# A change to a kernel

A Trainium2 kernel in Tile. Each change is traced through the code before it is run; then its result is given, and at the end why.

## The inputs

From the reference program:

~~~python
D_MODEL = 2048
BATCH = 1
SEQ = 256
DEPTH = 1
CHUNK = 64
Q_BLOCK = 128
ATT_HEADS = 4
ATT_HEAD_DIM = 128
ATT_V_DIM = 2 * ATT_HEAD_DIM
ATT_WIDTH = ATT_HEADS * ATT_V_DIM
ROPE_THETA = 10000.0
CONV_CH = D_MODEL - ATT_WIDTH
CONV_WIDTH = 31
QK_COLS = ATT_HEADS * 2 * ATT_HEAD_DIM
IN_COLS = 2 * QK_COLS + ATT_WIDTH + 2 * CONV_CH
MIX_WIDTH = ATT_WIDTH + CONV_CH
FFN_HIDDEN = int(math.ceil(8 * D_MODEL / 3 / 256) * 256)
EPS = 1e-6
LN_EPS = 1e-5
kernel_name = "hybrid_diffattn_conformerconv_block"
_drawn_inputs = setup_inputs
def setup_inputs(seed: int = 0) -> dict:
    key = jax.random.key(seed)
    ks = jax.random.split(key, 20)
    f32 = jnp.float32
    L = DEPTH
    d = ATT_HEAD_DIM
    nrm = lambda k, shape, s: jax.random.normal(k, shape, f32) * s
    return {
        "x": jax.random.normal(ks[0], (BATCH, SEQ, D_MODEL), f32),
        "norm1_g": 1.0 + nrm(ks[1], (L, D_MODEL), 0.02),
        "w_in": nrm(ks[2], (L, D_MODEL, IN_COLS), D_MODEL ** -0.5),
        "q_norm_g": 1.0 + nrm(ks[3], (L, d), 0.02),
        "k_norm_g": 1.0 + nrm(ks[4], (L, d), 0.02),
        "lambda_q1": nrm(ks[5], (L, d), 0.1),
        "lambda_k1": nrm(ks[6], (L, d), 0.1),
        "lambda_q2": nrm(ks[7], (L, d), 0.1),
        "lambda_k2": nrm(ks[8], (L, d), 0.1),
        "subln_g": 1.0 + nrm(ks[9], (L, ATT_V_DIM), 0.02),
        "conv_w": nrm(ks[10], (L, CONV_WIDTH, 1, CONV_CH), CONV_WIDTH ** -0.5),
        "conv_b": nrm(ks[11], (L, CONV_CH), 0.02),
        "conv_ln_g": 1.0 + nrm(ks[12], (L, CONV_CH), 0.02),
        "conv_ln_b": nrm(ks[13], (L, CONV_CH), 0.02),
        "w_out": nrm(ks[14], (L, MIX_WIDTH, D_MODEL), MIX_WIDTH ** -0.5),
        "norm2_g": 1.0 + nrm(ks[15], (L, D_MODEL), 0.02),
        "w_gate": nrm(ks[16], (L, D_MODEL, FFN_HIDDEN), D_MODEL ** -0.5),
        "w_up": nrm(ks[17], (L, D_MODEL, FFN_HIDDEN), D_MODEL ** -0.5),
        "w_down": nrm(ks[18], (L, FFN_HIDDEN, D_MODEL), FFN_HIDDEN ** -0.5),
    }
def setup_inputs(seed=0):
    import zlib
    import numpy as np
    out = dict(_drawn_inputs(seed))
    spreads = {}
    factors = {'norm1_g': 2.857,
     'q_norm_g': 5.88,
     'k_norm_g': 5.66,
     'lambda_k2': 3.823,
     'subln_g': 5.333,
     'conv_b': 3.369,
     'conv_ln_g': 6.362,
     'conv_ln_b': 7.004,
     'norm2_g': 4.373}
    for name, (base, spread) in spreads.items():
        noise = np.random.default_rng([zlib.crc32(name.encode()), seed]).standard_normal(out[name].shape)
        drawn = base * np.exp(spread * noise) if base else spread * noise
        out[name] = __import__('jax').numpy.asarray(drawn.astype(out[name].dtype))
    for name, factor in factors.items():
        out[name] = (out[name] * factor).astype(out[name].dtype)
    return out
~~~

## The kernel

This version passes the check below. Lines that stand in the diff are not repeated here, as marked.

~~~python
import math
from collections import deque
from contextlib import ExitStack
import numpy as np
import concourse.bass as bass
import concourse.tile as tile
from concourse import mybir
from concourse.masks import make_identity
from concourse._compat import with_exitstack
F32 = mybir.dt.float32
F32R = mybir.dt.float32r
AF = mybir.ActivationFunctionType
ALU = mybir.AluOpType
AX = mybir.AxisListType
P = 128
D = 2048
S = 256
NM = S // P
CHUNK = 64
H = 4
DH = 128
E = 2 * DH
CC = 1024
NCT = CC // P
W = 31
FF = 5632
KD = D // P
N = 512
EPS = 1e-6
LN_EPS = 1e-5
LAMBDA_INIT = 0.8 - 0.6 * math.exp(0.0)
# ... lines 32 to 40 stand in the diff
    ang = np.arange(S, dtype=np.float32)[:, None] * inv[None, :].astype(np.float32)
    c, s = np.cos(ang), np.sin(ang)
    return np.ascontiguousarray(
        np.stack([np.concatenate([c, c], -1), np.concatenate([-s, s], -1)], 1).astype(np.float32)
    )
@with_exitstack
def tile_block(
    ctx: ExitStack,
    tc: tile.TileContext,
    x, norm1_g, w_in, q_norm_g, k_norm_g, lambda_q1, lambda_k1, lambda_q2, lambda_k2,
    subln_g, conv_w, conv_b, conv_ln_g, conv_ln_b, w_out, norm2_g, w_gate, w_up, w_down,
    rope, out,
):
    nc = tc.nc
    PSUM = bass.MemoryType.PSUM
    act, dve, pool, pe, sp = nc.scalar, nc.vector, nc.gpsimd, nc.tensor, nc.sync
    const = ctx.enter_context(tc.tile_pool(name="const", bufs=1))
    lhs = ctx.enter_context(tc.tile_pool(name="lhs", bufs=KD))
    wp = ctx.enter_context(tc.tile_pool(name="wp", bufs=4))
    small = ctx.enter_context(tc.tile_pool(name="small", bufs=4))
    prestack = ExitStack()
    pre = prestack.enter_context(tc.tile_pool(name="pre", bufs=2))
# ... lines 63 to 71 stand in the diff
    pool.memset(neghalf, -0.5)
    NR = KD + KD + 2 + 3 * NCT
    rows = const.tile([NR, P], F32, tag="rows", name="rows")
    r0 = 0
    at = {}
    for key, src, n in (
        ("g1", norm1_g, KD), ("g2", norm2_g, KD), ("sg", subln_g, 2),
        ("cb", conv_b, NCT), ("lg", conv_ln_g, NCT), ("lb", conv_ln_b, NCT),
    ):
        act.dma_start(out=rows[r0 : r0 + n, :], in_=src.rearrange("o (k p) -> (o k) p", p=P))
        at[key] = r0
        r0 += n
    cols = const.tile([P, NR], F32, tag="cols", name="cols")
    ps = aux_ps.tile([P, N], F32, tag="aux", name="ps_cols")
    pe.transpose(ps[:, :NR], rows, ident[:NR, :NR])
    act.copy(cols, ps[:, :NR])
    def col(key, k):
        return cols[:, at[key] + k : at[key] + k + 1]
    cw = const.tile([P, NCT, W], F32, tag="cw", name="cw")
    gcs = {}
    neg_lam = const.tile([P, 1], F32, tag="neg_lam", name="neg_lam")
    def late_constants():
        cw_rows = [pre.tile([W, N], F32, tag="va", name="cw_rows") for _ in range(CC // N)]
        for i in range(CC // N):
            pool.dma_start(out=cw_rows[i], in_=conv_w.rearrange("o w i c -> (o w i) c")[:, i * N : (i + 1) * N])
        rt = [pre.tile([P, 2, DH], F32, tag="pr", name="rt") for _ in range(NM)]
        gb = pre.tile([P, 2, DH], F32, tag="p1", name="gb")
        lamv = pre.tile([P, 4, DH], F32, tag="vb", name="lamv")
        for m in range(NM):
            pool.dma_start(out=rt[m], in_=rope[m * P : (m + 1) * P])
        for i, g in enumerate((q_norm_g, k_norm_g)):
            pool.dma_start(out=gb[:, i, :], in_=g.partition_broadcast(P).rearrange("p o d -> p (o d)"))
        for i, v in enumerate((lambda_q1, lambda_k1, lambda_q2, lambda_k2)):
            pool.dma_start(out=lamv[:, i, :], in_=v.partition_broadcast(P).rearrange("p o d -> p (o d)"))
        pw = aux_ps.tile([P, N], F32, tag="aux", name="ps_cw")
        for ct in range(NCT):
            pe.transpose(pw[:, ct * W : (ct + 1) * W], cw_rows[ct * P // N][:, ct * P % N : ct * P % N + P], ident[:W, :W])
        act.copy(cw.rearrange("p c w -> p (c w)"), pw[:, : NCT * W])
        pool.tensor_scalar(cols[:, at["sg"] : at["sg"] + 2], cols[:, at["sg"] : at["sg"] + 2],
                           1.0 - LAMBDA_INIT, 0.0, ALU.mult, ALU.add)
        pool.tensor_scalar(gb[:, 0, :], gb[:, 0, :], 1.0 / math.sqrt(DH), 0.0, ALU.mult, ALU.add)
        for i, key in enumerate("qk"):
            for m in range(NM):
                t = const.tile([P, 2, DH], F32, tag=f"gcs{key}{m}", name=f"gcs{key}{m}")
                pool.tensor_tensor(t[:, 0, :], rt[m][:, 0, :], gb[:, i, :], ALU.mult)
                hd = DH // 2
                pool.tensor_tensor(t[:, 1, :hd], rt[m][:, 1, :hd], gb[:, i, hd:], ALU.mult)
                pool.tensor_tensor(t[:, 1, hd:], rt[m][:, 1, hd:], gb[:, i, :hd], ALU.mult)
                gcs[key, m] = t
        lp = pre.tile([P, 2, DH], F32, tag="wt", name="lp")
        for i in range(2):
            pool.tensor_tensor(lp[:, i, :], lamv[:, 2 * i, :], lamv[:, 2 * i + 1, :], ALU.mult)
        ls = const.tile([P, 2], F32, tag="ls", name="ls")
        dve.tensor_reduce(ls, lp, AX.X, ALU.add)
        le = const.tile([P, 2], F32, tag="le", name="le")
        act.activation(le, ls, AF.Exp)
        pool.tensor_tensor(neg_lam, le[:, 1:2], le[:, 0:1], ALU.subtract)
        pool.tensor_scalar(neg_lam, neg_lam, 1.0, -LAMBDA_INIT, ALU.mult, ALU.add)
    def rsqrt_mean(dst, ss, n, eps):
        k = dst.shape[-1]
        t = small.tile([P, 8], F32, tag="rsq", name="rsq")
        pool.tensor_scalar(t[:, :k], ss, 1.0 / n, eps, ALU.mult, ALU.add)
        pool.tensor_tensor(dst, t[:, :k], neghalf[:, :k], ALU.pow)
    def lhs_pair(pfx, k):
        hi = lhs.tile([P, S], F32R, tag="lhi", name=f"{pfx}hi{k}")
        lo = lhs.tile([P, S], F32R, tag="llo", name=f"{pfx}lo{k}")
        return hi, lo
    def split_scaled(pair, src, scale):
# ... lines 140 to 172 stand in the diff
        ks = list(ks)
        bkey = bkey if bkey is not None else ("b", len(chunks))
        for i in range(0, len(ks), NK):
            part = ks[i : i + NK]
# ... lines 177 to 260 stand in the diff
        if k == 0:
            dve.tensor_scalar(y[:, ct, :], src, wk, col("cb", ct), ALU.mult, ALU.add)
# ... lines 263 to 285 stand in the diff
            r = small.tile([P, 1], F32, tag="lnr", name="lnr")
            rsqrt_mean(r, mv[:, 1:2], 1.0, LN_EPS)
# ... lines 288 to 304 stand in the diff
                    lo = pre.tile([P, S], F32R, tag="mclo", name=f"mclo{ct}", bufs=NCT)
# ... lines 306 to 321 stand in the diff
                square_sum(ps[m][:, j * DH : (j + 1) * DH], ss[:, j : j + 1], scale=rstd1[m])
# ... lines 323 to 331 stand in the diff
            hd = DH // 2
            bc = lambda ap, n: ap.unsqueeze(1).to_broadcast([P, G, n])
            dve.tensor_tensor(t1, qn, bc(tab[:, 0, :], DH), ALU.mult)
# ... lines 335 to 348 stand in the diff
            for c in range(2):
# ... lines 350 to 355 stand in the diff
            pr = pre.tile([P, 2, S], F32, tag="pr", name="pr")
            sm = small.tile([P, 2], F32, tag="sm", name="sm")
# ... lines 358 to 372 stand in the diff
        pe.transpose(pt[:, 2, :], wts[1][:, P:], ident)
# ... lines 374 to 395 stand in the diff
                pe.transpose(pt[:, e, m * P : (m + 1) * P], atts[m][:, e * P : (e + 1) * P], ident)
        for e in range(2):
# ... lines 398 to 407 stand in the diff
    def out_done(n, ps):
# ... lines 409 to 414 stand in the diff
            for m in range(NM):
# ... lines 416 to 442 stand in the diff
                for m in range(NM):
                    c = (2 * t + i) * P
                    pe.transpose(pt[:, i, m * P : (m + 1) * P], aa[m][:, c : c + P], ident)
            hi = fp.tile([P, 2, S], F32R, tag="ahi", name="ahi", bufs=FGROUPS[0] * 2)
            lo = fp.tile([P, 2, S], F32R, tag="alo", name="alo", bufs=FGROUPS[0] * 2)
            act.copy(hi, pt)
# ... lines 449 to 483 stand in the diff
            block(w_gate, j * N, range(KD), fh, silu_done)
            block(w_up, j * N, range(KD), fh, lambda ps, j=j: up_done(j, ps))
# ... lines 486 to 498 stand in the diff
    "lambda_k2", "subln_g", "conv_w", "conv_b", "conv_ln_g", "conv_ln_b", "w_out", "norm2_g",
    "w_gate", "w_up", "w_down",
]
_FLAT = {"x": (S, D), "w_in": (D, 5120), "w_out": (D, D), "w_gate": (D, FF), "w_up": (D, FF), "w_down": (FF, D)}
def kernel(**inputs):
    import concourse.bacc as _bacc
    from concourse.bass_utils import run_bass_kernel_spmd as _run
    nc = _bacc.Bacc("TRN2", target_bir_lowering=False, num_devices=1)
    arrays, args = {}, []
    given = {name: np.asarray(inputs[name]) for name in _INS}
    given["rope"] = rope_constants()
    for name, a in given.items():
        a = np.ascontiguousarray(a.reshape(_FLAT.get(name, a.shape)))
# ... lines 512 to 518 stand in the diff
~~~

## The check

Each version is built for the chip and then run in the instruction-level simulator with its race detector on. The run must end, and the outputs must be finite and agree with the reference within bounds. A version can fail by a data race, a semaphore race, a deadlock, NaN or inf, wrong values, a read of memory that it has not written, or a refusal by the build. The simulator fills memory that was never written with NaN and refuses most reads of bytes that still belong to an earlier tile. Tile gives a tile its slot at its first write; tiles of one tag take their slots in the order in which the code first writes them, while other ready work may be reordered; a deadlock over slots is found when the kernel is built.

## Change 1, to the kernel above

~~~diff
--- before.py
+++ after.py
@@ -32,9 +32,13 @@
 THETA = 10000.0
 MASKED = -3.0e38
 NK = 2
+DEBUG = 1
 AHEAD = 3
-KTILE_US = 1.28
-TAP_US = 0.337
+RAW_BUFS = 5
+HL_BUFS = 4
+KTILE_US = 1.29
+TAP_US = 0.396
+LO_US = 0.568
 FGROUPS = (6, 5)
 def rope_constants():
     inv = np.float32(THETA) ** (-np.arange(0, DH, 2, dtype=np.float32) / np.float32(DH))
@@ -63,9 +67,6 @@
     acc_ps = ctx.enter_context(tc.tile_pool(name="acc", bufs=4, space=PSUM))
     aux_ps = ctx.enter_context(tc.tile_pool(name="aux", bufs=4, space=PSUM))
     h = [const.tile([P, D], F32, tag=f"h{m}", name=f"h{m}") for m in range(NM)]
-    def load_x(c):
-        for m in range(NM):
-            sp.dma_start(out=h[m][:, c * N : (c + 1) * N], in_=x[m * P : (m + 1) * P, c * N : (c + 1) * N])
     ident = const.tile([P, P], F32, tag="ident", name="ident")
     make_identity(nc, ident)
     neghalf = const.tile([P, 8], F32, tag="neghalf", name="neghalf")
@@ -94,7 +95,7 @@
         cw_rows = [pre.tile([W, N], F32, tag="va", name="cw_rows") for _ in range(CC // N)]
         for i in range(CC // N):
             pool.dma_start(out=cw_rows[i], in_=conv_w.rearrange("o w i c -> (o w i) c")[:, i * N : (i + 1) * N])
-        rt = [pre.tile([P, 2, DH], F32, tag="pr", name="rt") for _ in range(NM)]
+        rt = [pre.tile([P, 2, DH], F32, tag="pr", name="rt", bufs=4) for _ in range(NM)]
         gb = pre.tile([P, 2, DH], F32, tag="p1", name="gb")
         lamv = pre.tile([P, 4, DH], F32, tag="vb", name="lamv")
         for m in range(NM):
@@ -140,33 +141,23 @@
         hi, lo = pair
         act.activation(hi, src, AF.Copy, scale=scale)
         dve.scalar_tensor_tensor(lo, src, scale, hi.bitcast(F32), ALU.mult, ALU.subtract)
+    running = []
+    def start(gen):
+        running.append(gen)
+    def resume():
+        for g in list(running):
+            if next(g, StopIteration) is StopIteration:
+                running.remove(g)
     side = deque()
     credit = [0.0]
     def spend(us):
         credit[0] -= us
     def run_side():
-        credit[0] = min(credit[0] + NK * KTILE_US, NK * KTILE_US)
+        credit[0] = min(credit[0] + KTILE_US, KTILE_US)
         while side and credit[0] > 0:
             us, fn = side.popleft()
             spend(us)
             fn()
-    def drain_side():
-        print('left', len(side))
-        while side:
-            side.popleft()[1]()
-    def split_chunk(w, k0, nk, c0):
-        raw = wp.tile([P, NK, N], F32, tag="raw", name="raw", bufs=5)
-        parts = [(c0, N)] if isinstance(c0, int) else c0
-        o = 0
-        for c, n in parts:
-            sp.dma_start(out=raw[:, :nk, o : o + n],
-                         in_=w[k0 * P : (k0 + nk) * P, c : c + n].rearrange("(k p) n -> p k n", p=P))
-            o += n
-        hi = wp.tile([P, NK, N], F32R, tag="whi", name="whi")
-        lo = wp.tile([P, NK, N], F32R, tag="wlo", name="wlo")
-        act.copy(hi[:, :nk, :], raw[:, :nk, :])
-        dve.tensor_tensor(lo[:, :nk, :], raw[:, :nk, :], hi[:, :nk, :].bitcast(F32), ALU.subtract)
-        return hi, lo
     chunks = []
     before = {}
     def block(w, c0, ks, xs, done=None, bkey=None, first=True, last=True):
@@ -177,84 +168,119 @@
             end = i + NK >= len(ks)
             chunks.append(dict(w=w, k0=part[0], nk=len(part), c0=c0, xs=xs, bkey=bkey,
                                first=first and i == 0, last=last and end, done=done if end else None))
+    def split_chunk(w, k0, nk, c0, **_):
+        raw = wp.tile([P, NK, N], F32, tag="raw", name="raw", bufs=RAW_BUFS)
+        parts = [(c0, N)] if isinstance(c0, int) else c0
+        o = 0
+        for c, n in parts:
+            sp.dma_start(out=raw[:, :nk, o : o + n],
+                         in_=w[k0 * P : (k0 + nk) * P, c : c + n].rearrange("(k p) n -> p k n", p=P))
+            o += n
+        hi = wp.tile([P, NK, N], F32R, tag="whi", name="whi", bufs=HL_BUFS)
+        lo = wp.tile([P, NK, N], F32R, tag="wlo", name="wlo", bufs=HL_BUFS)
+        act.copy(hi[:, :nk, :], raw[:, :nk, :])
+        dve.tensor_tensor(lo[:, :nk, :], raw[:, :nk, :], hi[:, :nk, :].bitcast(F32), ALU.subtract)
+        spend(LO_US * nk)
+        return hi, lo
+    def operand(xs, k):
+        while (pair := xs(k)) is None:
+            if DEBUG: print("late", k, len(side))
+            while side:
+                side.popleft()[1]()
+            resume()
+        return pair
     accs = {}
+    def multiply(c, hi, lo):
+        key = c["bkey"]
+        if c["first"]:
+            accs[key] = [acc_ps.tile([P, N], F32, tag="acc", name="acc") for _ in range(NM)]
+        ps = accs[key]
+        for j in range(c["nk"]):
+            xhi, xlo = operand(c["xs"], c["k0"] + j)
+            st = c["first"] and j == 0
+            en = c["last"] and j == c["nk"] - 1
+            for m in range(NM):
+                ms = slice(m * P, (m + 1) * P)
+                pe.matmul(ps[m], xhi[:, ms], hi[:, j, :], start=st, stop=False)
+                pe.matmul(ps[m], xhi[:, ms], lo[:, j, :], start=False, stop=False)
+                pe.matmul(ps[m], xlo[:, ms], hi[:, j, :], start=False, stop=en)
+            resume()
+            run_side()
+        if c["done"]:
+            start(c["done"](ps))
     def run_chunks():
         ready = deque()
         n = len(chunks)
-        for i in range(n + AHEAD):
-            if i in before:
-                before[i]()
-            if i < n:
-                c = chunks[i]
-                ready.append(split_chunk(c["w"], c["k0"], c["nk"], c["c0"]))
-            if i < AHEAD:
-                continue
-            c = chunks[i - AHEAD]
-            hi, lo = ready.popleft()
-            key = c["bkey"]
-            if c["first"]:
-                accs[key] = [acc_ps.tile([P, N], F32, tag="acc", name="acc") for _ in range(NM)]
-            ps = accs[key]
-            for j in range(c["nk"]):
-                xhi, xlo = c["xs"](c["k0"] + j)
-                for m in range(NM):
-                    ms = slice(m * P, (m + 1) * P)
-                    st = c["first"] and j == 0
-                    en = c["last"] and j == c["nk"] - 1
-                    pe.matmul(ps[m], xhi[:, ms], hi[:, j, :], start=st, stop=False)
-                    pe.matmul(ps[m], xhi[:, ms], lo[:, j, :], start=False, stop=False)
-                    pe.matmul(ps[m], xlo[:, ms], hi[:, j, :], start=False, stop=en)
-            if c["done"]:
-                c["done"](ps)
-            spend(NK * 0.6)
-            run_side()
+        i = 0
+        for t in range(n):
+            while i < min(n, t + 1 + lead(t)):
+                if i in before:
+                    before[i]()
+                ready.append(split_chunk(**chunks[i]))
+                i += 1
+            multiply(chunks[t], *ready.popleft())
+        while running:
+            resume()
     xT = {}
     rstd1 = [const.tile([P, 1], F32, tag=f"rstd1_{m}", name=f"rstd1_{m}") for m in range(NM)]
-    ss1 = [small.tile([P, D // N], F32, tag=f"ss1_{m}", name=f"ss1_{m}", bufs=1) for m in range(NM)]
+    ss1 = [small.tile([P, KD // NK], F32, tag=f"ss1_{m}", name=f"ss1_{m}", bufs=1) for m in range(NM)]
     def square_sum(src, accum, **kw):
         junk = pre.tile([P, N], F32, tag="junk", name="junk", bufs=1)
         act.activation(junk[:, : src.shape[-1]], src, AF.Square, accum_out=accum, **kw)
+    def x_load(c):
+        cs = slice(c * NK * P, (c + 1) * NK * P)
+        for m in range(NM):
+            sp.dma_start(out=h[m][:, cs], in_=x[m * P : (m + 1) * P, cs])
     def x_chunk(c):
-        load_x(c)
-        for k in range(c * N // P, (c + 1) * N // P):
+        for k in range(c * NK, (c + 1) * NK):
             ps = aux_ps.tile([P, N], F32, tag="aux", name="ps_x")
             for m in range(NM):
                 pe.transpose(ps[:, m * P : (m + 1) * P], h[m][:, k * P : (k + 1) * P], ident)
             xT[k] = lhs_pair("x", k)
             split_scaled(xT[k], ps[:, :S], col("g1", k))
-        for m in range(NM):
-            square_sum(h[m][:, c * N : (c + 1) * N], ss1[m][:, c : c + 1])
-    def x_norm():
+    def x_squares():
+        for c in range(KD // NK):
+            while len(xT) < (c + 1) * NK:
+                yield
+            for m in range(NM):
+                square_sum(h[m][:, c * NK * P : (c + 1) * NK * P], ss1[m][:, c : c + 1])
+            yield
         for m in range(NM):
             ss = small.tile([P, 1], F32, tag="ss1", name="ss1")
             dve.tensor_reduce(ss, ss1[m], AX.X, ALU.add)
             rsqrt_mean(rstd1[m], ss, D, EPS)
     NB = N // P
+    HN = N // 2
     upad = [pre.tile([P, NB, S + W - 1], F32, tag=f"upad{b}", name=f"upad{b}", bufs=1) for b in range(CC // N)]
     for b in range(CC // N):
         pool.memset(upad[b][:, :, : W - 1], 0.0)
     y = pre.tile([P, NCT, S], F32, tag="y", name="y", bufs=1)
-    HN = N // 2
     def glu_done(b, ps):
+        yield
+        sig = []
+        for m in range(NM):
+            sig.append(pre.tile([P, HN], F32, tag="p1", name="sig"))
+            act.activation(sig[m], ps[m][:, :HN], AF.Sigmoid, scale=rstd1[m])
+        yield
         us = []
         for m in range(NM):
-            sig = pre.tile([P, HN], F32, tag="sig", name="sig")
-            act.activation(sig, ps[m][:, :HN], AF.Sigmoid, scale=rstd1[m])
-            u = pre.tile([P, HN], F32, tag="u", name="u")
-            dve.scalar_tensor_tensor(u, ps[m][:, HN:], rstd1[m], sig, ALU.mult, ALU.mult)
+            u = pre.tile([P, HN], F32, tag="wt", name="u")
+            dve.scalar_tensor_tensor(u, ps[m][:, HN:], rstd1[m], sig[m], ALU.mult, ALU.mult)
             us.append(u)
+        spend(0.7)
+        yield
         pt = aux_ps.tile([P, 2, S], F32, tag="aux", name="ps_u")
         for j in range(2):
             for m in range(NM):
                 pe.transpose(pt[:, j, m * P : (m + 1) * P], us[m][:, j * P : (j + 1) * P], ident)
         c0 = 2 * b
         act.copy(upad[c0 // NB][:, c0 % NB : c0 % NB + 2, W - 1 :], pt)
-        spend(0.7)
+        yield
         for k in range(W):
             for ct in (c0, c0 + 1):
                 side.append((TAP_US, lambda k=k, ct=ct: tap(k, ct)))
         if b % 2:
-            side.append((1.2, lambda: conv_back(b // 2)))
+            side.append((0.0, lambda: start(conv_back(b // 2))))
     def tap(k, ct):
         src = upad[ct // NB][:, ct % NB, k : k + S]
         wk = cw[:, ct, k : k + 1]
@@ -263,23 +289,27 @@
         else:
             dve.scalar_tensor_tensor(y[:, ct, :], src, wk, y[:, ct, :], ALU.mult, ALU.add)
     ytok = {}
-    stats = {}
-    def conv_back(b):
-        for m in range(NM):
-            pt = aux_ps.tile([P, N], F32, tag="aux", name="ps_y")
-            for i in range(N // P):
-                pe.transpose(pt[:, i * P : (i + 1) * P], y[:, b * (N // P) + i, m * P : (m + 1) * P], ident)
-            if m not in stats:
-                stats[m] = pre.tile([P, 2, dve.BN_STATS_DIM], F32, tag=f"stats{m}", name=f"stats{m}", bufs=1)
-            dve.bn_stats(stats[m][:, b, :], pt)
-            yt = upad[b].rearrange("p c s -> p (c s)")[:, m * N : (m + 1) * N]
-            act.copy(yt, pt)
-            ytok[m, b] = yt
-        if b == 1:
-            layer_norm()
+    stats = [small.tile([P, 2, dve.BN_STATS_DIM], F32, tag=f"stats{m}", name=f"stats{m}", bufs=1) for m in range(NM)]
     mixc = {}
     mixa = {}
-    def layer_norm():
+    def conv_back(b):
+        pts = []
+        for m in range(NM):
+            pt = aux_ps.tile([P, N], F32, tag="aux", name="ps_y")
+            for i in range(NB):
+                pe.transpose(pt[:, i * P : (i + 1) * P], y[:, b * NB + i, m * P : (m + 1) * P], ident)
+            pts.append(pt)
+        yield
+        for m in range(NM):
+            dve.bn_stats(stats[m][:, b, :], pts[m])
+            yt = upad[b].rearrange("p c s -> p (c s)")[:, m * N : (m + 1) * N]
+            act.copy(yt, pts[m])
+            ytok[m, b] = yt
+        spend(1.2)
+        if b == 0:
+            return
+        yield
+        lnr, lnb = [], []
         for m in range(NM):
             mv = small.tile([P, 2], F32, tag="mv", name="mv")
             dve.bn_aggr(mv, stats[m].rearrange("p a b -> p (a b)"))
@@ -288,17 +318,23 @@
             nmr = small.tile([P, 1], F32, tag="lnb", name="lnb")
             pool.tensor_tensor(nmr, mv[:, 0:1], r, ALU.mult)
             pool.tensor_scalar(nmr, nmr, -1.0, 0.0, ALU.mult, ALU.add)
-            for b in range(2):
-                act.activation(ytok[m, b], ytok[m, b], AF.Identity, bias=nmr, scale=r)
+            lnr.append(r)
+            lnb.append(nmr)
+        yield
+        yield
         for b in range(2):
-            for t in range(N // P // 2):
+            for m in range(NM):
+                act.activation(ytok[m, b], ytok[m, b], AF.Identity, bias=lnb[m], scale=lnr[m])
+            yield
+        for b in range(2):
+            for t in range(NB // 2):
                 pt = aux_ps.tile([P, 2, S], F32, tag="aux", name="ps_ln")
                 for j in range(2):
                     i = 2 * t + j
                     for m in range(NM):
                         pe.transpose(pt[:, j, m * P : (m + 1) * P], ytok[m, b][:, i * P : (i + 1) * P], ident)
                 for j in range(2):
-                    ct = b * (N // P) + 2 * t + j
+                    ct = b * NB + 2 * t + j
                     z = pre.tile([P, S], F32, tag="z", name="z")
                     act.activation(z, pt[:, j, :], AF.Silu, bias=col("lb", ct), scale=col("lg", ct))
                     hi = pre.tile([P, S], F32R, tag="mchi", name=f"mchi{ct}", bufs=NCT)
@@ -306,16 +342,14 @@
                     act.copy(hi, z)
                     dve.tensor_tensor(lo, z, hi.bitcast(F32), ALU.subtract)
                     mixc[ct] = (hi, lo)
+                spend(0.7)
+                yield
     v_sb = [pre.tile([P, H * E], F32, tag=f"v{m}", name=f"v{m}", bufs=1) for m in range(NM)]
     qkT = {key: pre.tile([P, 2 * H, S], F32, tag=f"{key}T", name=f"{key}T", bufs=1) for key in "qk"}
-    def v_done(b, ps):
-        for m in range(NM):
-            act.activation(v_sb[m][:, b * N : (b + 1) * N], ps[m], AF.Copy, scale=rstd1[m])
-        attend_values(2 * b)
-        attend_values(2 * b + 1)
     def qk_done(key, b, ps):
-        spend(4.2)
         G = N // DH
+        yield
+        fs = []
         for m in range(NM):
             ss = small.tile([P, G], F32, tag="ssq", name="ssq")
             for j in range(G):
@@ -323,9 +357,14 @@
             f = small.tile([P, G], F32, tag="fq", name="fq")
             rsqrt_mean(f, ss, DH, EPS)
             pool.tensor_scalar(f, f, rstd1[m], 0.0, ALU.mult, ALU.add)
+            fs.append(f)
+            yield
+        yield
+        for m in range(NM):
             qn = pre.tile([P, G, DH], F32, tag="va", name="qn")
             for j in range(G):
-                act.activation(qn[:, j, :], ps[m][:, j * DH : (j + 1) * DH], AF.Copy, scale=f[:, j : j + 1])
+                act.activation(qn[:, j, :], ps[m][:, j * DH : (j + 1) * DH], AF.Copy, scale=fs[m][:, j : j + 1])
+            yield
             t1 = pre.tile([P, G, DH], F32, tag="vb", name="t1")
             t2 = pre.tile([P, G, DH], F32, tag="vc", name="t2")
             tab = gcs[key, m]
@@ -335,14 +374,21 @@
             dve.tensor_tensor(t2[:, :, :hd], qn[:, :, hd:], bc(tab[:, 1, :hd], hd), ALU.mult)
             dve.tensor_tensor(t2[:, :, hd:], qn[:, :, :hd], bc(tab[:, 1, hd:], hd), ALU.mult)
             dve.tensor_tensor(t1, t1, t2, ALU.add)
+            spend(2.1)
+            yield
             pt = aux_ps.tile([P, G, P], F32, tag="aux", name="ps_qk")
             for j in range(G):
                 pe.transpose(pt[:, j, :], t1[:, j, :], ident)
             act.copy(qkT[key][:, b * G : (b + 1) * G, m * P : (m + 1) * P], pt)
+        if key == "q":
+            yield
+            for hd in (2 * b, 2 * b + 1):
+                start(attend_scores(hd))
+                yield
+                yield
     wTs = {}
     def attend_scores(hd):
-        spend(2.6)
-        wts = []
+        scs = []
         for m in range(NM):
             L = (m + 1) * P
             sc = aux_ps.tile([P, 2, S], F32, tag="aux", name="ps_s")
@@ -350,23 +396,50 @@
                 g = 2 * hd + c
                 pe.matmul(sc[:, c, :L], qkT["q"][:, g, m * P : (m + 1) * P], qkT["k"][:, g, :L],
                           start=True, stop=True)
+            scs.append(sc)
+        yield
+        prs, sms = [], []
+        for m in range(NM):
+            L = (m + 1) * P
+            sc = scs[m]
             dve.memset(sc[:CHUNK, :, L - CHUNK : L], MASKED)
             nmx = small.tile([P, 2], F32, tag="nmx", name="nmx")
             dve.tensor_reduce(nmx, sc[:, :, :L], AX.X, ALU.max, negate=True)
-            pr = pre.tile([P, 2, S], F32, tag="pr", name="pr")
+            pr = pre.tile([P, 2, S], F32, tag="pr", name="pr", bufs=4)
             sm = small.tile([P, 2], F32, tag="sm", name="sm")
             for c in range(2):
                 act.activation(pr[:, c, :L], sc[:, c, :L], AF.Exp, bias=nmx[:, c : c + 1],
                                accum_out=sm[:, c : c + 1])
+            prs.append(pr)
+            sms.append(sm)
+        spend(1.4)
+        yield
+        yield
+        rs, a1s = [], []
+        for m in range(NM):
             r = small.tile([P, 2], F32, tag="r", name="r")
-            dve.reciprocal(r, sm)
+            dve.reciprocal(r, sms[m])
             a1 = small.tile([P, 1], F32, tag="a1", name="a1")
             pool.tensor_tensor(a1, r[:, 1:2], neg_lam, ALU.mult)
+            rs.append(r)
+            a1s.append(a1)
+        spend(0.3)
+        yield
+        p1s = []
+        for m in range(NM):
+            L = (m + 1) * P
             p1 = pre.tile([P, S], F32, tag="p1", name="p1")
-            act.activation(p1[:, :L], pr[:, 1, :L], AF.Copy, scale=a1)
+            act.activation(p1[:, :L], prs[m][:, 1, :L], AF.Copy, scale=a1s[m])
+            p1s.append(p1)
+        yield
+        wts = []
+        for m in range(NM):
+            L = (m + 1) * P
             wt = pre.tile([P, S], F32, tag="wt", name="wt")
-            dve.scalar_tensor_tensor(wt[:, :L], pr[:, 0, :L], r[:, 0:1], p1[:, :L], ALU.mult, ALU.add)
+            dve.scalar_tensor_tensor(wt[:, :L], prs[m][:, 0, :L], rs[m][:, 0:1], p1s[m][:, :L], ALU.mult, ALU.add)
             wts.append(wt)
+        spend(0.7)
+        yield
         pt = aux_ps.tile([P, 3, P], F32, tag="aux", name="ps_wt")
         pe.transpose(pt[:, 0, :], wts[0][:, :P], ident)
         pe.transpose(pt[:, 1, :], wts[1][:, :P], ident)
@@ -374,22 +447,39 @@
         wT = pre.tile([P, 3, P], F32, tag="wT", name="wT")
         act.copy(wT, pt)
         wTs[hd] = wT
+    def v_done(b, ps):
+        yield
+        for m in range(NM):
+            act.activation(v_sb[m][:, b * N : (b + 1) * N], ps[m], AF.Copy, scale=rstd1[m])
+        yield
+        for hd in (2 * b, 2 * b + 1):
+            start(attend_values(hd))
+            yield
     def attend_values(hd):
-        spend(0.7)
+        while hd not in wTs:
+            yield
         wT = wTs.pop(hd)
-        atts = []
+        os_, rs, atts = [], [], []
         for m in range(NM):
             o = aux_ps.tile([P, N], F32, tag="aux", name="ps_o")
             for k in range(m + 1):
                 pe.matmul(o[:, :E], wT[:, (0 if m == 0 else 1 + k), :], v_sb[k][:, hd * E : (hd + 1) * E],
                           start=k == 0, stop=k == m)
+            os_.append(o)
+        yield
+        for m in range(NM):
             ss = small.tile([P, 1], F32, tag="sso", name="sso")
-            square_sum(o[:, :E], ss)
+            square_sum(os_[m][:, :E], ss)
             r = small.tile([P, 1], F32, tag="ro", name="ro")
             rsqrt_mean(r, ss, E, EPS)
+            rs.append(r)
+        yield
+        yield
+        for m in range(NM):
             at_ = pre.tile([P, E], F32, tag="att", name="att")
-            act.activation(at_, o[:, :E], AF.Copy, scale=r)
+            act.activation(at_, os_[m][:, :E], AF.Copy, scale=rs[m])
             atts.append(at_)
+        yield
         pt = aux_ps.tile([P, 2, S], F32, tag="aux", name="ps_at")
         for e in range(2):
             for m in range(NM):
@@ -398,10 +488,7 @@
             mixa[2 * hd + e] = lhs_pair("a", 2 * hd + e) if hd >= 2 else tuple(
                 pre.tile([P, S], F32R, tag=t, name=t, bufs=4) for t in ("mahi", "malo"))
             split_scaled(mixa[2 * hd + e], pt[:, e, :], col("sg", e))
-    def q_done(b, ps):
-        qk_done("q", b, ps)
-        attend_scores(2 * b)
-        attend_scores(2 * b + 1)
+        spend(0.7)
     hT = {}
     ss2 = [const.tile([P, 4], F32, tag=f"ss2_{m}", name=f"ss2_{m}") for m in range(NM)]
     rstd2 = [const.tile([P, 1], F32, tag=f"rstd2_{m}", name=f"rstd2_{m}") for m in range(NM)]
@@ -409,6 +496,7 @@
         cs = slice(n * N, (n + 1) * N)
         for m in range(NM):
             dve.tensor_tensor(h[m][:, cs], h[m][:, cs], ps[m], ALU.add)
+        yield
         for t in range(N // P):
             k = n * (N // P) + t
             pt = aux_ps.tile([P, N], F32, tag="aux", name="ps_h")
@@ -416,27 +504,37 @@
                 pe.transpose(pt[:, m * P : (m + 1) * P], h[m][:, k * P : (k + 1) * P], ident)
             hT[k] = lhs_pair("h", k)
             split_scaled(hT[k], pt[:, :S], col("g2", k))
+            if t % 2:
+                yield
         for m in range(NM):
             square_sum(h[m][:, cs], ss2[m][:, n : n + 1])
         if n == D // N - 1:
+            yield
             for m in range(NM):
                 ss = small.tile([P, 1], F32, tag="ssh", name="ssh")
                 dve.tensor_reduce(ss, ss2[m], AX.X, ALU.add)
                 rsqrt_mean(rstd2[m], ss, D, EPS)
+            yield
+            yield
+            prestack.close()
+            ffn["pool"] = ctx.enter_context(tc.tile_pool(name="ffn", bufs=1))
     ffn = {}
     actT = {}
     sil = {}
     def silu_done(ps):
+        yield
         for m in range(NM):
             sil[m] = ffn["pool"].tile([P, N], F32, tag="sil", name="sil", bufs=4)
             act.activation(sil[m], ps[m], AF.Silu, scale=rstd2[m])
     def up_done(j, ps):
         fp = ffn["pool"]
+        yield
         aa = []
         for m in range(NM):
             a = fp.tile([P, N], F32, tag="a", name="a", bufs=4)
             dve.scalar_tensor_tensor(a, ps[m], rstd2[m], sil[m], ALU.mult, ALU.mult)
             aa.append(a)
+        yield
         for t in range(N // P // 2):
             pt = aux_ps.tile([P, 2, S], F32, tag="aux", name="ps_a")
             for i in range(2):
@@ -449,35 +547,29 @@
             dve.tensor_tensor(lo, pt, hi.bitcast(F32), ALU.subtract)
             for i in range(2):
                 actT[j * (N // P) + 2 * t + i] = (hi[:, i, :], lo[:, i, :])
+            yield
     def down_done(g, n, ps):
         cs = slice(n * N, (n + 1) * N)
         for m in range(NM):
             dve.tensor_tensor(h[m][:, cs], h[m][:, cs], ps[m], ALU.add)
             if g == len(FGROUPS) - 1:
                 sp.dma_start(out=out[m * P : (m + 1) * P, cs], in_=h[m][:, cs])
+        yield
     QC, KC, VC, AC, GC = 0, 1024, 2048, 3072, 4096
-    fx = lambda k: xT[k]
-    fm = lambda k: mixa[k] if k < 8 else mixc[k - 8]
-    fh = lambda k: hT[k]
-    fa = lambda k: actT[k]
+    fx, fh, fa = xT.get, hT.get, actT.get
+    fm = lambda k: mixa.get(k) if k < 8 else mixc.get(k - 8)
     for b in range(CC // HN):
         block(w_in, [(GC + b * HN, HN), (AC + b * HN, HN)], range(KD), fx, lambda ps, b=b: glu_done(b, ps))
     for b in range(2):
         block(w_in, KC + b * N, range(KD), fx, lambda ps, b=b: qk_done("k", b, ps))
-        block(w_in, QC + b * N, range(KD), fx, lambda ps, b=b: q_done(b, ps))
+        block(w_in, QC + b * N, range(KD), fx, lambda ps, b=b: qk_done("q", b, ps))
         block(w_in, VC + b * N, range(KD), fx, lambda ps, b=b: v_done(b, ps))
     for ks, first, last in ((range(0, 4), True, False), (range(4, 8), False, False), (range(8, 16), False, True)):
         for n in range(2):
             block(w_out, n * N, ks, fm, (lambda ps, n=n: out_done(n, ps)) if last else None,
                   bkey=("o", n), first=first, last=last)
-        if not last:
-            n_conv = len(chunks)
     for n in range(2, 4):
         block(w_out, n * N, range(16), fm, lambda ps, n=n: out_done(n, ps))
-    def to_ffn():
-        prestack.close()
-        ffn["pool"] = ctx.enter_context(tc.tile_pool(name="ffn", bufs=1))
-    n_ffn = len(chunks)
     j0 = 0
     for g, nb in enumerate(FGROUPS):
         for j in range(j0, j0 + nb):
@@ -486,13 +578,18 @@
         for n in range(D // N):
             block(w_down, n * N, range(j0 * 4, (j0 + nb) * 4), fa, lambda ps, g=g, n=n: down_done(g, n, ps))
         j0 += nb
-    per = N // P // NK
-    for c in range(D // N):
-        before[c * per] = lambda c=c: x_chunk(c)
-    before[D // N * per - 1] = x_norm
-    before[D // N * per] = late_constants
-    before[n_ffn + AHEAD] = to_ffn
-    before[n_conv + AHEAD] = drain_side
+    XC = KD // NK
+    lead = lambda t: 1 if t < XC else AHEAD
+    def x_first(c):
+        if c == 0:
+            x_load(0)
+        if c + 1 < XC:
+            x_load(c + 1)
+        x_chunk(c)
+    for c in range(XC):
+        before[c] = lambda c=c: x_first(c)
+    before[2] = lambda: (x_first(2), start(x_squares()))
+    before[XC] = late_constants
     run_chunks()
 _INS = [
     "x", "norm1_g", "w_in", "q_norm_g", "k_norm_g", "lambda_q1", "lambda_k1", "lambda_q2",
@@ -512,7 +609,7 @@
         arrays[f"in_{name}_dram"] = a
         args.append(nc.dram_tensor(f"in_{name}_dram", a.shape, mybir.dt.from_np(a.dtype), kind="ExternalInput").ap())
     args.append(nc.dram_tensor("out_0_dram", (S, D), F32, kind="ExternalOutput").ap())
-    with tile.TileContext(nc, schedule_with_timeline_sim=True) as tc:
+    with tile.TileContext(nc) as tc, tc.manual_schedule():
         tile_block(tc, *args)
     r = _run(nc, [arrays], core_ids=[0])
     return np.asarray(r.results[0]["out_0_dram"]).reshape(1, S, D)
~~~

### Trace

1. Hunks in order.
   - Constants: adds `RAW_BUFS`, `HL_BUFS`, `LO_US`.
   - `load_x` is removed. `rt` gets `bufs=4` on tag `pr`.
   - `start`/`resume` keep a list of generators. `drain_side` is removed.
   - `split_chunk` moves; `operand` and `multiply` are new; `run_chunks` uses `lead`.
   - x is loaded in 256-column pieces; `ss1` grows from 4 to 8 columns.
   - `glu_done`, `conv_back`, `qk_done`, `attend_scores`, `attend_values`, `v_done`, `out_done`, `silu_done`, `up_done` and `down_done` become generators. `sig` and `u` take tags `p1` and `wt`; `stats` moves to `small`; `pr` gets 4 slots.
   - Operand getters return None when late. The `before` keys change, and `tc.manual_schedule()` replaces the timeline scheduling.

2. Weight slots. Could a chunk be split before its slot's reader is emitted? For t=0..7 `lead` is 1, so t=0 splits chunks 0 and 1, and t=7 splits chunk 8. At t=8, `i < 12` splits 9, 10 and 11. In steady state chunk t+3 is split before `multiply` of t. Four `whi` slots then hold t..t+3, and chunk t-1 has already been multiplied. The five `raw` slots hold nothing beyond their split. No wait points forward.

3. x and rstd1. `x_first(c)` loads c+1 and transposes c, with `x_load(0)` at c=0, so all eight loads are issued, each before its transposes. `before[2]` replaces the loop's entry but calls `x_first(2)` itself. Chunk t reads `xT[2t]`, `xT[2t+1]`, written at `before[t]`.
   `x_squares` starts at t=1: c=0,1 in t=1, c=2,3 in t=2, c=4 in t=3, c=5 in t=4, c=6 in t=5, c=7 at the first resume of t=6 and `rstd1` at the second. `glu_done(0)` starts after t=7, so its `scale=rstd1[m]` reads written bytes. `ss1` has 8 columns and all 8 are filled.

4. Constants. `before[8]` runs inside t=7, ahead of any tap, `sig` or `qn`. `gb`, `lp`, `cw_rows`, `lamv` and `rt` are all finished with inside that call, so their tags are free in emitted order. `gcs` and `cw` exist before use.

5. Accumulators: 4 slots, 2 per block. Number the k-tiles T: GLU 0-63, K0 64-79, Q0 80-95, V0 96-111, K1 112-127, Q1 128-143, V1 144-159. A block needs the slots of the block two back; `qk_done` last reads `ps` at its seventh resume, well inside 16. At T160 output n=0 takes Q1's slots (last read T150). At T164 n=1 takes V1's, read at T161. At T192 n=2 takes n=0's, read by `out_done` at T184. At T208 n=3 takes n=1's.

6. Aux PSUM has 4 slots, and generators hold tiles across yields. Can a fifth be wanted before a reader is emitted? `attend_values` holds two `o` tiles from its first step to its fourth, and two of them run one resume apart.
   V0 ends at T111: `v_done` starts head 0 at T114 and head 1 at T115. Head 0 writes `o` at T115 and head 1 at T116; head 0's last read is at T118. All four slots are taken from T116 to T118. Any other aux tile first written there would wait on a reader emitted later.

7. Who else could land there? Q0 ends at T95. `qk_done("q")` starts scores at T105 and T107; those write `sc` at T106 and T108, release it at T107 and T109, and write the last `ps_wt` at T112 and T114. All precede T115. K1's `qk_done` begins after T127. That leaves `conv_back`.

8. `conv_back(0)` starts on credit, so the count is needed. Taps start at T20 with 4 taps and credit -0.294. Two tiles then earn 2.58 - 1.136 = 1.444. It needs 120 more taps, 47.52. Other spends by T95 are three GLU 0.7s (T34, T50, T66) and K0's 4.2: 6.3 in all. Needed income is 54.114; T94 gives 37×1.444 = 53.428 and T95 gives 54.718. So it starts at T95, writes two `ps_y` at T96, reads them at T97 and returns. At T96 and T97 `qk_done` holds no aux tile. No overlap with T116.

9. `conv_back(1)` needs another 49.1. By T160 income is about 101 and spends about 30, short of 96.9; T176 gives 112.6, still short. The second full window, T164 to T166 (heads 2 and 3), therefore holds no convolution tile, unless `operand` drains early.
   Does it? `mixa[4]` is wanted at T168. V1 ends at T159; head 2 runs T163 to T167 and writes `mixa[4]`, `mixa[5]` in the resume ending T167. Head 3 finishes at T168, and `mixa[6]` is wanted at T170. No early drain.

10. At T176 `operand` finds `mixc[0]` missing, empties `side` and starts `conv_back(1)` after the last tap. Repeated `resume()` calls reach the first `mixc` write on the seventh. No heads are running, so two `ps_y` and then single `ps_ln` tiles fit. Later pairs come one resume per tile, ahead of use. The loop ends.

11. Two-slot SBUF tags. Head 0's `p1` is written at T110 and read at T111; head 1's at T112. `wt`: T111 read T112, then T113. `att`: at T119 head 0's transposes run ahead of head 1's `at_` because `running` keeps start order. `wT` holds heads 0 and 1, read at T115 and T116. `pr` holds two heads in 4 slots. `sig` to `u` to transpose spans T17 to T19 with no other user.

12. `lhs`, 16 slots: x0-15, then a4-7 after x's last read at T159, then h0-11, then h12-15. The last four need a4-7 free, and block n=3 has been multiplied by then. `hT[12]` is wanted 12 tiles into the gate block; `out_done(3)` writes it within three resumes.

13. FFN. `prestack.close()` comes at the seventh resume of `out_done(3)`, after all `mixc` use, and the pool exists before `silu_done` at tile 16. `sil` is read by `up_done` before the next gate block refills it. `ahi` has 12 slots for 12 tiles, reused after group 0's down blocks. The final `while running` emits the last `down_done`, with its output DMA.

14. Space. `sig` and `u` give back 2×2×1024 = 4096 bytes; `pr` adds 2×2048 = 4096. `stats` only changes pool; `ss1` goes from 16 to 32 bytes within its 32-byte pad. In bytes: const about 23,072, `lhs` 32,768, `wp` 53,248, `small` about 2,000, `pre` 100,288, about 211,400 against the usable about 208 KiB of the Trainium skill's SBUF page. It fits, with no net growth.

15. Legality. GpSimd touches only SBUF tiles, as the Trainium skill's PSUM page demands; the `ps` and `os_` reads are on ScalarE and VectorE. Arithmetic is unchanged; only emission order moved. The lines hidden inside `out_done` and `up_done` are loop heads.

16. Weighing. No fault was met. The riskiest new access is the aux slot taken while two `attend_values` hold all four; the convolution's start at T95 and its drain at T176 keep it clear. The residue is how `manual_schedule` treats slots, which the printed lines do not show. The forecast is a pass.

Verdict before the run: it passes the check (chance of passing: 84 in 100).

### Result

The version passed the check.

## Why change 1 passed

A near version deadlocked:

~~~text
DeadlockException: Deadlock detected!
Tile pr_1758 (needed by I-1760, InstActivation from kernel.py::410) is waiting for a slot of tag 'pr' (without tag= or offset=, a tile's tag is its name) of pool 'pre' (bufs=2); all of that tag's slots are held by pr_1712, pr_1719.
Tile raw_1969 (needed by I-1970, InstDMACopy from kernel.py::176) is waiting for a slot of tag 'raw' (without tag= or offset=, a tile's tag is its name) of pool 'wp' (bufs=5); all of that tag's slots are held by raw_1769, raw_1803, raw_1841, raw_1874, raw_1928.
If the tiles on a line above must be live at the same time, raise bufs= for their tag or give some of them another tag.
[cut]
~~~

From that version to this one:

~~~diff
--- before.py
+++ after.py
@@ -96,5 +96,5 @@
         for i in range(CC // N):
             pool.dma_start(out=cw_rows[i], in_=conv_w.rearrange("o w i c -> (o w i) c")[:, i * N : (i + 1) * N])
-        rt = [pre.tile([P, 2, DH], F32, tag="pr", name="rt") for _ in range(NM)]
+        rt = [pre.tile([P, 2, DH], F32, tag="pr", name="rt", bufs=4) for _ in range(NM)]
         gb = pre.tile([P, 2, DH], F32, tag="p1", name="gb")
         lamv = pre.tile([P, 4, DH], F32, tag="vb", name="lamv")
@@ -241,8 +241,9 @@
     def x_squares():
         for c in range(KD // NK):
+            while len(xT) < (c + 1) * NK:
+                yield
             for m in range(NM):
                 square_sum(h[m][:, c * NK * P : (c + 1) * NK * P], ss1[m][:, c : c + 1])
-            if c % 2:
-                yield
+            yield
         for m in range(NM):
             ss = small.tile([P, 1], F32, tag="ss1", name="ss1")
@@ -259,10 +260,10 @@
         sig = []
         for m in range(NM):
-            sig.append(pre.tile([P, HN], F32, tag="sig", name="sig"))
+            sig.append(pre.tile([P, HN], F32, tag="p1", name="sig"))
             act.activation(sig[m], ps[m][:, :HN], AF.Sigmoid, scale=rstd1[m])
         yield
         us = []
         for m in range(NM):
-            u = pre.tile([P, HN], F32, tag="u", name="u")
+            u = pre.tile([P, HN], F32, tag="wt", name="u")
             dve.scalar_tensor_tensor(u, ps[m][:, HN:], rstd1[m], sig[m], ALU.mult, ALU.mult)
             us.append(u)
@@ -405,5 +406,5 @@
             nmx = small.tile([P, 2], F32, tag="nmx", name="nmx")
             dve.tensor_reduce(nmx, sc[:, :, :L], AX.X, ALU.max, negate=True)
-            pr = pre.tile([P, 2, S], F32, tag="pr", name="pr")
+            pr = pre.tile([P, 2, S], F32, tag="pr", name="pr", bufs=4)
             sm = small.tile([P, 2], F32, tag="sm", name="sm")
             for c in range(2):
~~~

The tightest place is `pr` in `attend_scores`. `qk_done` starts two heads with two `yield`s between them, so the second runs two resumes behind. By the code, head 0 starts at T105 and writes its two `pr` tiles at T107. It last reads them at T111, in the `wt` step (`prs[m][:, 0, :L]`). Head 1 writes its two at T109, so four must live from T109 to T111. `bufs=4` on both `pr` tiles gives exactly four.

The near version had two. Its message names `pr_1758`, needed by activation I-1760, waiting while `pr_1712` and `pr_1719` hold the tag. By the repair diff's numbering, line 410 there is the `Exp` activation, so this is the later head's write against the earlier head's pair. The earlier head's `p1` activation, one of the readers that would free its pair, comes later on the same engine, so the wait could not end. The `raw` line is likely a consequence: weight splits stopped behind the blocked activation.

The extra 4096 bytes are paid for by moving `sig` to tag `p1` and `u` to `wt`. Without that, the total of about 211,360 would become about 215,456, above the SBUF page's usable about 208 KiB; not run.

The rule comes from the message and the code: a tag is safe with as many slots as tiles written up to and including the first one's last use, any tile that this last use itself writes counted too; with fewer, a writer can wait on a reader that stands behind it on its own engine, as here.

On a chip. No chip run of this version is shown, and a pass in the simulator leaves that open.

The trace in hindsight. Step 11 decided it, though briefly: "`pr` holds two heads in 4 slots". Its `p1` and `wt` times (T110 to T113) are right and imply the T109 to T111 overlap, which it did not spell out.

Step 15 is false in "Arithmetic is unchanged": `ss1` now sums eight 256-column partials where it summed four of 512. That is only a regrouping of the sum. Step 15's last sentence is false as well: the lines that the diff skips in `up_done` are printed in the kernel, and besides a loop head they hold the transposes, the `ahi` and `alo` tiles and an `act.copy`.

The rest recounts correctly: the start of `conv_back(0)` at T95 (54.718 against 54.114), the aux windows T116 to T118 and T164 to T166, and 211,360 bytes against "about 211,400".

The pass settles step 16's doubt about `manual_schedule` for this order. That a fifth aux tile would deadlock is not run.

To carry over. When straight-line stages become interleaved generators under a manual schedule, count for each tag the tiles written from a tile's first write up to and including its last use, across all instances running together, and check that the slots cover it.
